# A change to a kernel

A Trainium2 kernel in Tile. Each change is traced through the code before it is run; then its result is given, and at the end why.

## The inputs

From the reference program:

~~~python
D_MODEL = 1024
BATCH = 1
SEQ = 256
DEPTH = 2
N_MIXERS = 2
N_POOL_GROUPS = 4
POOL_GROUP = D_MODEL // N_POOL_GROUPS
POOL_WINDOWS = (2, 4, 8, 16)
N_HEADS = 16
QK_NOPE = 64
QK_ROPE = 32
V_HEAD = 64
Q_LORA = D_MODEL // 4
KV_LORA = D_MODEL // 8
ROPE_THETA = 10000.0
D_FF = 11 * D_MODEL // 4
Q_BLOCK = 128
EPS = 1e-6
N_MOD = 9
N_POOL_LAYERS = (DEPTH + 1) // 2
N_MLA_LAYERS = DEPTH // 2
ATTN_SCALE = (QK_NOPE + QK_ROPE) ** -0.5
DEPTH_2 = 1
CONV_DIM = 512
CONV_WIDTH = 3
NSA_HEADS = 8
NSA_KV_GROUPS = 2
NSA_HPG = NSA_HEADS // NSA_KV_GROUPS
NSA_HEAD_DIM = 64
NSA_DIM = NSA_HEADS * NSA_HEAD_DIM
CMP_LEN = 32
CMP_STRIDE = 16
CMP_HIDDEN = 256
SLC_LEN = 64
SLC_TOPN = 8
SLC_FORCE_BONUS = 1e6
WINDOW = 512
NSA_QBLOCK = 64
GDN_HEADS = 4
GDN_HEAD_DIM = 128
GDN_DIM = GDN_HEADS * GDN_HEAD_DIM
GDN_CONV = 4
GDN_CHUNK = 64
N_BRANCH = 3
BRANCH_DIM = 512
D_IN = 3 * CONV_DIM + NSA_DIM + 6 * NSA_KV_GROUPS * NSA_HEAD_DIM + 3 * NSA_HEADS + 4 * GDN_DIM + 2 * GDN_HEADS
def setup_inputs(seed=0):
    out = dict(first_inputs(seed))
    for name, value in second_inputs(seed + 1).items():
        if name != "x":
            out[name + "_2"] = value
    return out
def setup_inputs(seed=0):
    import zlib
    import numpy as np
    out = dict(_drawn_inputs(seed))
    spreads = {}
    factors = {'pool_b': 3.349,
     'mla_q_norm': 4.126,
     'norm_mix_2': 5.455,
     'nsa_qk_gain_2': 57.127,
     'cmp_pe_2': 64.0,
     'gdn_a_log_2': 3.159,
     'gdn_out_gain_2': 64.0,
     'b_gate_2': 24.499,
     'norm_ffn_2': 19.041,
     'b_router_group_2': 26.766,
     'b_router_expert_2': 57.524,
     'cmp_w1_2': 3.42,
     'cmp_w2_2': 3.11}
    for name, (base, spread) in spreads.items():
        noise = np.random.default_rng([zlib.crc32(name.encode()), seed]).standard_normal(out[name].shape)
        drawn = base * np.exp(spread * noise) if base else spread * noise
        out[name] = __import__('jax').numpy.asarray(drawn.astype(out[name].dtype))
    for name, factor in factors.items():
        out[name] = (out[name] * factor).astype(out[name].dtype)
    return out
~~~

## The kernel

This version passes the check below. Parts that the changes do not touch are left out, as marked.

~~~python
import math
from contextlib import ExitStack, contextmanager
import numpy as np
import concourse.bass as bass
import concourse.tile as tile
from concourse import mybir
F32 = mybir.dt.float32
F32R = mybir.dt.float32r
I32 = mybir.dt.int32
AF = mybir.ActivationFunctionType
OP = mybir.AluOpType
AX = mybir.AxisListType
PSUM = bass.MemoryType.PSUM
S, D, FF = 256, 1024, 2816
KT = D // 128
EPS = 1e-6
class Core:
# ... lines 18 to 30 left out
    def pool(self, ctx, name, bufs=1, **kw):
        return ctx.enter_context(self.tc.tile_pool(name=name, bufs=bufs, reuse_waits="tile", **kw))
    def ring(self, ctx, tag, raw, split, side=None):
        pool = self.pool(ctx, "ring" + tag, side=side)
        for use, n in (("raw", raw), ("whi", split), ("wlo", split)):
            if n:
                self.rings[use].append((pool, n))
                self.turn[use] = 0
        ctx.callback(self.unring, pool)
    def unring(self, pool):
        for use in self.rings:
            self.rings[use] = [z for z in self.rings[use] if z[0] is not pool]
            self.turn[use] = 0
    def slot(self, use):
        which = sorted(((j + 0.5) / n + 1e-6 * i, i) for i, (_, n) in enumerate(self.rings[use]) for j in range(n))
        pool, n = self.rings[use][which[self.turn[use] % len(which)][1]]
        self.turn[use] += 1
        shape, dt = ([128, 2048], F32) if use == "raw" else ([128, 1024], F32R)
        return pool.tile(shape, dt, name=use, tag=use, bufs=n)
    def banks(self, ctx, tag, **n):
        self.nbank = n
        self.ps = ctx.enter_context(self.tc.tile_pool(name="ps" + tag, bufs=1, space=PSUM, reuse_waits="tile"))
    def bank(self, use):
        return self.ps.tile([128, 512], F32, name=use, tag=use, bufs=self.nbank[use])
    def acc(self):
        return self.bank("mm")
    def tp(self):
        return self.bank("tp")
    def small(self, n, name):
        return self.work.tile([128, n], F32, name=name, tag="small", bufs=24)
# ... lines 61 to 75 left out
        raw = self.slot("raw")
# ... lines 77 to 79 left out
    def weight(self, src, shape, raw=None):
        raw = self.load(src, shape) if raw is None else raw.rearrange("p (a b) -> p a b", a=shape[0])
# ... lines 82 to 92 left out
        mm = self.nc.tensor.matmul
        mm(out, xh, wh, start=start, stop=False)
        mm(out, xh, wl, start=False, stop=False)
        mm(out, xl, wh, start=False, stop=stop)
# ... lines 97 to 99 left out
    def vectors(self, name, parts):
# ... lines 101 to 104 left out
        at, sl = 0, []
# ... lines 106 to 110 left out
        t = self.tp()
# ... lines 112 to 115 left out
class Ada:
# ... lines 117 to 131 left out
        self.at = 0
# ... lines 133 to 146 left out
    def piece(self, l, s, v, j):
# ... lines 148 to 150 left out
        raw = k.ada.tile([128, 2, D], F32, name="araw", tag="araw", bufs=2)
        nc.sync.dma_start(raw, a["ada_w"][l].rearrange("(p j) n -> p j n", j=8)[:, 2 * j:2 * j + 2, vec * D:(vec + 1) * D])
        if j == 0:
            self.acc = k.ada.tile([128, D], F32, name="aacc", bufs=2)
        for i in range(2):
            c = self.c[:, 2 * j + i:2 * j + i + 1]
            if j == 0 and i == 0:
                nc.vector.tensor_scalar_mul(self.acc, raw[:, i, :], c)
            else:
                nc.vector.scalar_tensor_tensor(self.acc, raw[:, i, :], c, self.acc, op0=OP.mult, op1=OP.add)
        if j < 3:
            return
        if v < 2:
            p = k.tp()
            for m in range(KT):
                nc.tensor.matmul(p[:, m:m + 1], self.acc[:, m * 128:(m + 1) * 128], k.ones[:, 0:1], start=True, stop=True)
# ... lines 167 to 171 left out
        else:
            b = k.ada.tile([1, D], F32, name="brow", bufs=1)
            nc.sync.dma_start(b, a["ada_b"][l:l + 1, vec * D:(vec + 1) * D])
            nc.vector.tensor_add(self.acc[0:1, :], self.acc[0:1, :], b)
            r = k.ada.tile([128, D], F32, name="modg")
            nc.sync.dma_start(r, a["norm_g"][l, 2 * s + 1:2 * s + 2, :].partition_broadcast(128))
            for h in range(2):
                p = k.tp()
                nc.tensor.matmul(p, k.ones, self.acc[:, h * 512:(h + 1) * 512], start=True, stop=True)
# ... lines 181 to 183 left out
def norm_t(k, x):
    nc = k.nc
    y = k.work.tile([128, D], F32, name="y", bufs=2)
# ... lines 187 to 191 left out
def modulate(k, t, y, A, B, into=None):
# ... lines 193 to 198 left out
    for q in range(2):
        p = k.tp()
        h = k.work.tile([128, 4, 128], F32, name="hfull", tag="silu")
# ... lines 202 to 215 left out
def residual(k, x, halves, G, weight):
    nc = k.nc
    ss = k.small(2, "ss2")
    us = [k.work.tile([128, 512], F32, name="res_u", tag="silu") for h in range(2)]
# ... lines 220 to 229 left out
def ffn(k, ada, x, l, s, which):
    nc, a = k.nc, k.a
    w_in = a["ffn_w_in"][l, which].rearrange("(k p) f -> p k f", p=128)
# ... lines 233 to 248 left out
    def load(i):
        kind, c, g, k0, nk, w = pieces[i]
        if kind == "in":
            f0 = g * FF + c * 512
            loaded[i] = k.weight(w_in[:, k0:k0 + nk, f0:f0 + w], (nk, w))
        else:
            loaded[i] = k.weight(w_out[:, k0:k0 + 2, :], (2, D))
    def step(t, i):
# ... lines 257 to 259 left out
        if kind == "in":
# ... lines 261 to 263 left out
            if k0 == 0:
                st[g] = k.acc()
# ... lines 266 to 268 left out
            if k0 + nk == KT and g == 1:
                sl = k.work.tile([128, 512], F32, name="silu", bufs=2)
                nc.scalar.activation(sl[:, :w], st[0][:, :w], AF.Silu)
                nc.vector.tensor_mul(sl[:, :w], sl[:, :w], st[1][:, :w])
                p = k.tp()
# ... lines 274 to 278 left out
        else:
            if k0 == 0:
                st["o"] = [k.acc(), k.acc()]
# ... lines 282 to 302 left out
def pool(k, ada, x):
# ... lines 304 to 306 left out
    G = ada.need(0, 1, 2)
# ... lines 308 to 313 left out
    for m in range(KT):
        p = k.acc()
# ... lines 316 to 323 left out
    for t in range(2):
        halves = []
        for h in range(2):
            p = k.acc()
# ... lines 328 to 353 left out
def mla(k, ada, x):
    nc, a = k.nc, k.a
    A, B = ada.need(1, 1, 1), ada.need(1, 1, 0)
    G = ada.need(1, 1, 2)
# ... lines 358 to 363 left out
    w_in = a["mla_w_in"][0].rearrange("(k p) f -> p k f", p=128)
    ws = [k.weight(w_in[:, 4 * q:4 * q + 4, :], (4, 416)) for q in range(2)]
    cT = [k.mix.tile([128, 3, S], F32R, name=f"cT{z}") for z in "hl"]
    kr = k.mix.tile([128, S], F32, name="kr")
    for t in range(2):
        p = k.acc()
# ... lines 370 to 380 left out
        q = k.tp()
# ... lines 382 to 393 left out
    for t in range(2):
        for h in range(2):
            p = k.acc()
# ... lines 397 to 400 left out
    o = [k.work.tile([128, 16, 64], F32, name=f"o{t}", tag="y") for t in range(2)]
    den = [k.mix.tile([128, 16], F32, name=f"den{t}") for t in range(2)]
    wq, qT, kT = {}, {}, {}
    def keys(c):
# ... lines 405 to 409 left out
        for h in range(2):
            p = k.acc()
# ... lines 412 to 417 left out
    def queries(c, t):
        sl = slice(t * 128, (t + 1) * 128)
        p = k.acc()
# ... lines 421 to 429 left out
    def queries_t(c, t, qr):
        sl = slice(t * 128, (t + 1) * 128)
        pt = k.tp()
# ... lines 433 to 435 left out
    def scores(c, t, h):
        sl = slice(t * 128, (t + 1) * 128)
        p = k.bank("sc")
# ... lines 439 to 447 left out
    def turn(e):
        pt = k.tp()
# ... lines 450 to 454 left out
    def values(c, t, h, eT):
        po = k.bank("po")
        for i in range(2):
            hd = 4 * c + 2 * h + i
            for j in range(2):
                z = (2 * i + j) * 128
                nc.tensor.matmul(po[:, i * 64:(i + 1) * 64], eT[:, z:z + 128], v[:, j, hd * 64:hd * 64 + 64], start=j == 0, stop=j == 1)
        hd = 4 * c + 2 * h
        r = k.small(2, "rden")
        nc.vector.reciprocal(r, den[t][:, hd:hd + 2])
        nc.vector.tensor_mul(o[t][:, hd:hd + 2, :], po[:, :128].rearrange("p (i d) -> p i d", i=2),
                             r.rearrange("p (i o) -> p i o", o=1).to_broadcast([128, 2, 64]))
    keys(0)
    qr = [queries(0, t) for t in range(2)]
    for t in range(2):
        queries_t(0, t, qr[t])
    units = [(c, t, h) for c in range(4) for t in range(2) for h in range(2)]
    E_, T_ = {}, {}
    for n in range(len(units) + 2):
        if n < len(units):
            E_[n] = scores(*units[n])
            c, t, h = units[n]
            if c < 3:
                i = n % 4
                if i == 0:
                    keys(c + 1)
                elif i == 3:
                    queries_t(c + 1, 0, qr[0])
                    queries_t(c + 1, 1, qr[1])
                else:
                    qr[i - 1] = queries(c + 1, i - 1)
        if 1 <= n <= len(units):
            T_[n - 1] = turn(E_.pop(n - 1))
        if n >= 2:
            values(*units[n - 2], T_.pop(n - 2))
    w_o = a["mla_w_o"][0].rearrange("(k p) n -> p k n", p=128)
    oT = []
    for t in range(2):
        oh = k.mix.tile([128, KT, 128], F32R, name=f"oh{t}", tag=f"hh{t}")
        ol = k.mix.tile([128, KT, 128], F32R, name=f"ol{t}", tag=f"hl{t}")
        of = o[t].rearrange("p h d -> p (h d)")
        for q in range(2):
            p = k.tp()
            for i in range(4):
                nc.tensor.transpose(p[:, i * 128:(i + 1) * 128], of[:, (4 * q + i) * 128:(4 * q + i + 1) * 128], k.ident)
            k.split(oh[:, 4 * q:4 * q + 4, :], ol[:, 4 * q:4 * q + 4, :], p.rearrange("p (a b) -> p a b", a=4))
        oT.append((oh, ol))
    out = [[k.acc(), k.acc()] for t in range(2)]
    for m in range(KT):
        if m % 2 == 0:
            ws = k.weight(w_o[:, m:m + 2, :], (2, D))
        wh, wl = ws[m % 2]
        for t in range(2):
            for h in range(2):
                cl = slice(h * 512, (h + 1) * 512)
# ... lines 510 to 515 stand in the diff
def mid(v, n):
    return v.rearrange("p (o m) -> p o m", o=1).to_broadcast([v.shape[0], n, v.shape[1]])
class Hybrid:
    def __init__(self, k, x, moe):
        self.k, self.x, self.moe = k, x, moe
        nc, a = k.nc, k.a
        self.w_in = a["w_in_2"][0].rearrange("(k p) f -> p k f", p=128)
        vt, sl = k.vectors("v2", [
            a["norm_mix_2"].rearrange("o (m p) -> (o m) p", p=128),
            a["b_gate_2"].rearrange("o (m p) -> (o m) p", p=128),
            a["conv_a_w_2"].rearrange("o j (m p) -> (o j m) p", p=128),
            a["gdn_conv_w_2"].rearrange("o j (m p) -> (o j m) p", p=128),
        ])
        self.nmix, self.bg, self.cva, self.cvg = (vt[:, z] for z in sl)
        self.norm()
    def con(self, name, shape):
        t = self.p.tile(shape, F32, name=name)
        self.k.nc.scalar.dma_start(t, self.k.a[name])
        return t
    def row(self, name, src, n):
        t = self.p.tile([128, n], F32, name=name)
        self.k.nc.scalar.dma_start(t, src.partition_broadcast(128))
        return t
    def norm(self):
        k = self.k
# ... lines 541 to 550 stand in the diff
                k.mm3(p[:, j * S:(j + 1) * S], wh[:, j * 128:(j + 1) * 128], wl[:, j * 128:(j + 1) * 128],
                      self.h[0][:, m, :], self.h[1][:, m, :], m == 0, m == KT - 1)
        return p
    def tok(self, c0, n):
        k = self.k
        ps = [k.acc(), k.acc()]
        for q in range(2):
            ws = k.weight(self.w_in[:, 4 * q:4 * q + 4, c0:c0 + n], (4, n))
            for t in range(2):
                sl = slice(t * 128, (t + 1) * 128)
                for i in range(4):
                    m = 4 * q + i
                    k.mm3(ps[t][:, :n], self.h[0][:, m, sl], self.h[1][:, m, sl], *ws[i], m == 0, m == KT - 1)
        return ps
    def conv(self, out, src, w, j0, width, blocks):
        nc = self.k.nc
        nc.vector.tensor_scalar_mul(out, src, w[:, (width - 1) * blocks + j0:(width - 1) * blocks + j0 + 1])
        for d in range(1, width):
            c = (width - 1 - d) * blocks + j0
            nc.vector.scalar_tensor_tensor(out[:, d:], src[:, :S - d], w[:, c:c + 1], out[:, d:], op0=OP.mult, op1=OP.add)
    def l2(self, ss, n, eps_n, mul=1.0):
        return self.k.rms(ss, eps_n, mul, cols=n)
    def gdn_in(self):
        k = self.k
        nc, a = k.nc, k.a
        self.qkv = self.p.tile([128, 12, S], F32, name="qkv")
        for b in (4, 6, 8, 10, 0, 2):
            p = self.feat(self.w_in, 2840 + b * 128)
            for j in range(2):
                self.conv(self.qkv[:, b + j, :], p[:, j * S:(j + 1) * S], self.cvg, b + j, 4, 12)
            z = self.qkv[:, b:b + 2, :]
            nc.scalar.activation(z, z, AF.Silu)
        self.sz = [self.p.tile([128, 512], F32, name=f"sz{t}") for t in range(2)]
        self.beta = self.p.tile([128, 2, 4], F32, name="beta")
        self.g = self.p.tile([128, 2, 4], F32, name="g")
        u = self.p.tile([128, 2, 4], F32, name="ua")
        p0 = self.tok(4376, 260)
        for t in range(2):
            nc.scalar.activation(self.sz[t][:, :260], p0[t][:, :260], AF.Silu)
        p1 = self.tok(4636, 260)
        al = self.row("a_log", a["gdn_a_log_2"], 4)
        dt = self.row("dt_bias", a["gdn_dt_bias_2"], 4)
        for t in range(2):
            nc.scalar.activation(self.sz[t][:, 260:], p1[t][:, :252], AF.Silu)
            nc.vector.tensor_add(u[:, t, :], p1[t][:, 256:260], dt)
            nc.scalar.activation(self.beta[:, t, :], p1[t][:, 252:256], AF.Sigmoid)
        ea = self.p.tile([128, 4], F32, name="ea")
        nc.scalar.activation(ea, al, AF.Exp)
        m = self.p.tile([128, 2, 4], F32, name="um")
        nc.vector.scalar_tensor_tensor(m, u, -1.0, u, op0=OP.mult, op1=OP.max)
        e = self.p.tile([128, 2, 4], F32, name="ue")
        nc.scalar.activation(e, m, AF.Exp, scale=-1.0)
        d = self.p.tile([128, 2, 4], F32, name="ud")
        nc.vector.tensor_scalar_add(d, e, 2.0)
        nc.vector.reciprocal(d, d)
        nc.vector.tensor_mul(e, e, d)
# ... lines 607 to 623 left out
    def gp(self):
        return self.k.bank("gp").rearrange("p (h d) -> p h d", h=4)
# ... lines 626 to 628 left out
    def gdn_prep(self, t):
        k = self.k
        nc = k.nc
        mm, tr = nc.tensor.matmul, nc.tensor.transpose
# ... lines 633 to 635 left out
        p = self.gp()
# ... lines 637 to 642 left out
        p = self.gp()
# ... lines 644 to 650 left out
        pk = self.gp()
        self.four(lambda h: tr(pk[:, h, :], q[:, 4 + h, sl], k.ident))
        sq = k.work.tile([128, 4, 128], F32, name="gsq", tag="junk", bufs=1)
# ... lines 654 to 656 left out
        sq2 = k.work.tile([128, 4, 128], F32, name="gsq2", tag="y")
        nc.scalar.activation(sq2, q[:, 0:4, sl], AF.Square)
        p = self.gp()
# ... lines 660 to 672 left out
        p = self.gp()
# ... lines 674 to 676 left out
        p = self.gp()
# ... lines 678 to 680 left out
        p = self.gp()
# ... lines 682 to 687 left out
        p = self.gp()
# ... lines 689 to 691 left out
        p = self.gp()
        self.four(lambda h: mm(p[:, h, :], knT[:, h, :], q[:, h, sl], start=True, stop=True))
        at = self.g4("attnT", "attnT")
# ... lines 695 to 697 left out
        for i in range(1, 6):
            C = self.g4("C", "gc")
            nc.gpsimd.tensor_mul(C, MT, mid(self.lev[:, i, :], 4))
            p = self.gp()
# ... lines 702 to 704 left out
            p1 = self.gp()
            self.four(lambda h: mm(p1[:, h, :], W[:, h, :], X[:, h, :], start=True, stop=True))
            X2 = self.g4("X")
            if i < 5:
                p2 = self.gp()
# ... lines 710 to 716 left out
        pv = self.gp()
# ... lines 718 to 720 left out
        p = self.gp()
        self.four(lambda h: mm(p[:, h, :], X[:, h, :], vb[:, h, :], start=True, stop=True))
        u = self.g4("u", "u")
        nc.scalar.copy(u, p)
        p = self.gp()
        self.four(lambda h: mm(p[:, h, :], ke[:, h, :], X[:, h, :], start=True, stop=True))
        wT = self.g4("wT", "wT")
        nc.scalar.copy(wT, p)
        return dict(er=er, kd=kd, at=at, qd=qd, u=u, wT=wT, rq=rq)
    def gdn_scan(self, t, d):
        k = self.k
        nc = k.nc
        mm = nc.tensor.matmul
        o = self.g4("o")
        for j in range(2):
            r = slice(64 * j, 64 * j + 64)
            first, last = t == 0 and j == 0, t == 1 and j == 1
            st = self.state
            if first:
                vn = d["u"]
            else:
                p = self.gp()
                self.four(lambda h: mm(p[r, h, :], d["wT"][:, h, r], st[:, h, :], start=True, stop=True))
                vn = self.g4("vn")
                nc.vector.tensor_sub(vn[r], d["u"][r], p[r])
            if not last:
                ps = self.gp()
                self.four(lambda h: mm(ps[:, h, :], d["kd"][r, h, :], vn[r, h, :], start=True, stop=True))
                new = self.g4("state", "state")
                for h in range(4):
                    if first:
                        nc.vector.tensor_copy(new[:, h, :], ps[:, h, :])
                    else:
                        nc.vector.scalar_tensor_tensor(new[:, h, :], st[:, h, :], d["er"][:, h, 64 * j + 63:64 * j + 64], ps[:, h, :],
                                                       op0=OP.mult, op1=OP.add)
                self.state = new
            po = self.gp()
            for h in range(4):
                if not first:
                    mm(po[r, h, :], d["qd"][:, h, r], st[:, h, :], start=True, stop=False)
                mm(po[r, h, :], d["at"][r, h, r], vn[r, h, :], start=first, stop=True)
            nc.vector.tensor_mul(o[r], po[r], b3(d["rq"][r, :], 128))
        sq = k.work.tile([128, 4, 128], F32, name="gsq", tag="junk", bufs=1)
        ss = k.small(4, "sso")
        nc.scalar.activation(sq, o, AF.Square)
        nc.vector.tensor_reduce(ss, sq, axis=AX.X, op=OP.add)
        rn = k.rms(ss, 128.0, cols=4)
        nc.vector.tensor_mul(o, o, b3(rn, 128))
        nc.vector.tensor_mul(o, o, mid(self.gain, 4))
        nc.vector.tensor_mul(o, o, self.sz[t].rearrange("p (h e) -> p h e", h=4))
        self.to_feat(self.yT[2], t, o.rearrange("p h e -> p (h e)"))
    def to_feat(self, dst, t, y):
        k = self.k
        p = k.tp()
        for m in range(4):
            k.nc.tensor.transpose(p[:, m * 128:(m + 1) * 128], y[:, m * 128:(m + 1) * 128], k.ident)
        sl = slice(t * 128, (t + 1) * 128)
        k.split(dst[0][:, :, sl], dst[1][:, :, sl], p.rearrange("p (a b) -> p a b", a=4))
    def short_conv(self):
# ... lines 780 to 794 stand in the diff
        k = self.k
# ... lines 796 to 802 stand in the diff
        k = self.k
        nc, a = k.nc, k.a
        mm, tr = nc.tensor.matmul, nc.tensor.transpose
        rows = self.p.tile([128, 128], F32, name="gr")
        nc.gpsimd.memset(rows, 0.0)
        for i in range(2):
            nc.scalar.dma_start(rows[0:4, i * 64:(i + 1) * 64], a["nsa_qk_gain_2"][0])
        nc.scalar.dma_start(rows[32:64, :], a["cmp_pe_2"].rearrange("o k (j l) d -> (o k j) (l d)", l=2))
        p = k.tp()
        tr(p[:, 0:64], rows[0:64, :], k.ident[0:64, 0:64])
        self.qg = self.p.tile([128, 4], F32, name="qg")
        nc.vector.tensor_copy(self.qg, p[:, 0:4])
        pe = self.p.tile([128, 2, 16], F32, name="pe")
        nc.vector.tensor_copy(pe, p[:, 32:64].rearrange("p (k j) -> p k j", k=2))
        qs = self.p.tile([128, 1], F32, name="qs")
        nc.vector.tensor_scalar_mul(qs, self.qg[:, 0:1], 0.125)
        self.qT = self.p.tile([128, 4, S], F32, name="nqT")
        pq = self.tok(1536, 512)
        for t in range(2):
            v = pq[t].rearrange("p (h d) -> p h d", h=8)
            self.heads(v, 8, t, lambda z, t=t: self.q_out(z, t, qs))
        self.kT = self.p.tile([128, 4, S], F32, name="nkT")
        self.v = self.p.tile([128, 2, 2, 128], F32, name="nv")
        self.ng = self.p.tile([128, 2, 24], F32, name="ng")
        U2 = self.p.tile([128, 4, S], F32, name="U2")
        p1 = self.tok(2048, 512)
        for t in range(2):
            c = self.p.tile([128, 4, 2, 64], F32, name="ucm", tag="hw", bufs=2)
            src = p1[t][:, 0:256].rearrange("p (k d) -> p k d", k=4)
            for i in range(2):
                nc.scalar.copy(c[:, :, i, :], src)
            nc.scalar.copy(self.v[:, t, 0, :], p1[t][:, 384:512])
            p = k.tp()
            for m in range(4):
                tr(p[:, m * 128:(m + 1) * 128], c[:, m].rearrange("p i d -> p (i d)"), k.ident)
            pv = p.rearrange("p (m s) -> p m s", m=4)
            nc.vector.tensor_copy(U2[0:64, :, t * 128:(t + 1) * 128], pv[0:64])
            if t == 0:
                nc.vector.tensor_copy(U2[64:128, :, 0:127], pv[64:128, :, 1:128])
            else:
                nc.vector.tensor_copy(U2[64:128, :, 127:255], pv[64:128])
            self.heads(p1[t][:, 256:384].rearrange("p (h d) -> p h d", h=2), 2, t, lambda z, t=t: self.k_out(z, t, 0))
        p2 = self.tok(2560, 280)
        for t in range(2):
# ... lines 847 to 853 stand in the diff
        sq = self.p.tile([128, n, 64], F32, name="hsq", tag="hw", bufs=2)
        nc.scalar.activation(sq, v, AF.Square)
        ss = k.small(n, "hss")
        nc.vector.tensor_reduce(ss, sq, axis=AX.X, op=OP.add)
        rn = k.rms(ss, 64.0, cols=n)
        z = self.p.tile([128, n, 64], F32, name="hz", tag="hw2", bufs=2)
        nc.vector.tensor_mul(z, v, b3(rn, 64))
        out(z)
    def q_out(self, z, t, qs):
        k = self.k
        p = k.tp()
        zf = z.rearrange("p h d -> p (h d)")
        for m in range(4):
            k.nc.tensor.transpose(p[:, m * 128:(m + 1) * 128], zf[:, m * 128:(m + 1) * 128], k.ident)
        k.nc.scalar.mul(self.qT[:, :, t * 128:(t + 1) * 128], p.rearrange("p (m s) -> p m s", m=4), qs)
    def k_out(self, z, t, kind):
        k = self.k
        nc = k.nc
        d = self.p.tile([128, 2, 2, 64], F32, name="kdup", bufs=2)
        nc.gpsimd.tensor_copy(d[:, :, 0, :], z)
        nc.gpsimd.tensor_copy(d[:, :, 1, :], z)
        p = k.tp()
        for m in range(2):
            nc.tensor.transpose(p[:, m * 128:(m + 1) * 128], d[:, m].rearrange("p i d -> p (i d)"), k.ident)
        nc.vector.tensor_scalar_mul(self.kT[:, 2 * kind:2 * kind + 2, t * 128:(t + 1) * 128],
                                    p[:, :256].rearrange("p (m s) -> p m s", m=2), self.qg[:, 2 + kind:3 + kind])
    def compress(self, U2, pe):
        k = self.k
        nc, a = k.nc, k.a
        mm, tr = nc.tensor.matmul, nc.tensor.transpose
        w1 = a["cmp_w1_2"][0].rearrange("k (j p) f -> k p j f", p=128)
        w2 = self.p.tile([128, 2, 2, 64], F32, name="cw2")
        nc.scalar.dma_start(w2.rearrange("p k j d -> p (k j) d"), a["cmp_w2_2"][0].rearrange("k (j p) d -> p (k j) d", p=128))
        self.kcT = self.p.tile([128, 2, 32], F32, name="kcT")
        nc.gpsimd.memset(self.kcT, 0.0)
        self.vbd = self.p.tile([128, 8, 64], F32, name="vbd")
        rep = self.con("rep", [32, 128])
        bdm = self.con("bdm", [128, 8])
        for kd in range(2):
            R = self.p.tile([128, 16, 32], F32, name="R", bufs=2)
            nc.gpsimd.memset(R, 0.0)
            for g in range(2):
                base = U2[:, 2 * kd + g, :]
                src = bass.AP(base.tensor, base.offset, [list(base.ap[0]), [2, 16], [16, 15]])
                nc.gpsimd.tensor_copy(R[:, :, 16 * g:16 * g + 15], src)
            nc.gpsimd.tensor_copy(R[:, :, 31:32], pe[:, kd, :].rearrange("p (j o) -> p j o", o=1))
            ph = k.acc()
            for q in range(2):
                wv = k.load(w1[kd, :, 8 * q:8 * q + 8, :], (8, 256))
                if q == 0:
                    w0 = wv
            for fb in range(2):
                for j in range(16):
                    w = (w0 if j < 8 else wv)[:, j % 8, fb * 128:(fb + 1) * 128]
                    mm(ph[:, fb * 32:(fb + 1) * 32], w, R[:, j, :], start=j == 0, stop=j == 15)
# ... lines 909 to 913 left out
            po = k.tp()
# ... lines 915 to 917 left out
            if kd == 0:
# ... lines 919 to 926 left out
                p = k.tp()
# ... lines 928 to 931 left out
            else:
                nc.vector.tensor_copy(c[:, 0, :], po[0:32, 0:64])
                p = k.tp()
# ... lines 935 to 942 left out
    def nsa_attn(self, t):
        k = self.k
        nc = k.nc
        mm, tr = nc.tensor.matmul, nc.tensor.transpose
# ... lines 947 to 949 left out
        pc = k.acc()
        for b in range(4):
            mm(pc[:, b * 32:(b + 1) * 32], self.qT[:, b, sl], self.kcT[:, b // 2], start=True, stop=True)
        sc = self.p.tile([128, 8, 16], F32, name="sc", bufs=2)
        nc.vector.tensor_add(sc, pc[:, :128].rearrange("p (h n) -> p h n", h=8), self.amc[:, t])
# ... lines 955 to 957 left out
        nc.scalar.activation(sc, sc, AF.Exp)
        nc.vector.tensor_reduce(den[:, 0, :], sc, axis=AX.X, op=OP.add)
        p = k.tp()
        tr(p[:, :128], sc.rearrange("p h n -> p (h n)"), k.ident)
        pcT = self.p.tile([128, 128], F32, name="pcT")
        nc.scalar.copy(pcT, p[:, :128])
        po = [k.acc(), k.acc()]
        for h in range(8):
            r = slice((h % 2) * 64, (h % 2) * 64 + 64)
            g = h // 4
            p = k.bank("gp")
            pv = p.rearrange("p (k s) -> p k s", k=2)[:, :, :nk]
            for kd in range(2):
                mm(pv[:, kd, :], self.qT[r, h // 2, sl], self.kT[r, 2 * kd + g, :nk], start=True, stop=True)
            s = self.p.tile([128, 2, S], F32, name="ns", bufs=2)
            nc.vector.scalar_tensor_tensor(s[:, :, :nk], mid(self.dm[:, t, :nk], 2), SLOPES[h], pv, op0=OP.mult, op1=OP.add)
            mx = k.small(2, "nmx")
            nc.vector.tensor_reduce(mx, s[:, :, :nk], axis=AX.X, op=OP.max, negate=True)
            for kd in range(2):
                nc.scalar.activation(s[:, kd, :nk], s[:, kd, :nk], AF.Exp, bias=mx[:, kd:kd + 1], accum_out=den[:, 1 + kd, h:h + 1])
            pt = k.tp()
            for kd in range(2):
                for j in range(t + 1):
                    z = ((t + 1) * kd + j) * 128
                    tr(pt[:, z:z + 128], s[:, kd, j * 128:(j + 1) * 128], k.ident)
            sT = self.p.tile([128, 512], F32, name="nsT", bufs=2)
            nc.vector.tensor_copy(sT[:, :2 * nk], pt[:, :2 * nk])
            for kd in range(2):
                for j in range(t + 1):
                    z = ((t + 1) * kd + j) * 128
                    mm(po[kd][:, h * 64:(h + 1) * 64], sT[:, z:z + 128], self.v[:, j, kd, g * 64:(g + 1) * 64], start=j == 0, stop=j == t)
        rd = self.p.tile([128, 3, 8], F32, name="nrd", bufs=2)
        nc.vector.reciprocal(rd, den)
        nc.vector.tensor_mul(rd, rd, self.ng[:, t, :].rearrange("p (b h) -> p b h", b=3))
        nc.vector.tensor_scalar_mul(rd[:, 0, :], rd[:, 0, :], self.vc[:, t:t + 1])
        y = k.work.tile([128, 8, 64], F32, name="yn", tag="y")
        w = self.p.tile([128, 8, 64], F32, name="ynw", bufs=2)
        hd = lambda z: z.rearrange("p (h d) -> p h d", h=8)
        nc.vector.tensor_mul(y, hd(po[0]), b3(rd[:, 1, :], 64))
        nc.vector.tensor_mul(w, hd(po[1]), b3(rd[:, 2, :], 64))
        nc.gpsimd.tensor_add(y, y, w)
        pcv = k.acc()
        mm(pcv, pcT, self.vbd.rearrange("p h d -> p (h d)"), start=True, stop=True)
        w = self.p.tile([128, 8, 64], F32, name="ynw2", tag="ynw", bufs=2)
        nc.vector.tensor_mul(w, hd(pcv), b3(rd[:, 0, :], 64))
        nc.vector.tensor_add(y, y, w)
        self.to_feat(self.yT[1], t, y.rearrange("p h d -> p (h d)"))
    def branch(self, r):
        k = self.k
        nc, a = k.nc, k.a
        w = a["w_branch_2"][0].rearrange("r (k p) d -> r p k d", p=128)
        m = self.gt[:, 0:KT, :]
        if r == 1:
            self.mh = [k.mix.tile([128, KT, S], F32R, name=f"M{z}", tag=f"H{z}") for z in "hl"]
            mh = self.mh
# ... lines 1013 to 1019 stand in the diff
                        k.mm3(p[:, j * S:(j + 1) * S], ws[i][0][:, cl], ws[i][1][:, cl], self.yT[r][0][:, i, :], self.yT[r][1][:, i, :],
                              i == 0, i == 3)
                d = 4 * c + 2 * b
                pv = p.rearrange("p (j s) -> p j s", j=2)
                gt = self.gt[:, r * 8 + d:r * 8 + d + 2, :]
                nc.vector.tensor_mul(gt, pv, gt)
                if r:
                    nc.gpsimd.tensor_add(m[:, d:d + 2, :], m[:, d:d + 2, :], gt)
                if r == 1:
                    k.split(mh[0][:, d:d + 2, :], mh[1][:, d:d + 2, :], m[:, d:d + 2, :])
    def merge(self):
        k = self.k
        nc, a = k.nc, k.a
        mh = self.mh
        w_out = a["w_out_2"][0].rearrange("(k p) n -> p k n", p=128)
        out = [[k.acc(), k.acc()] for t in range(2)]
        for q in range(4):
            ws = k.weight(w_out[:, 2 * q:2 * q + 2, :], (2, D))
            for t in range(2):
                sl = slice(t * 128, (t + 1) * 128)
                for h in range(2):
                    cl = slice(h * 512, (h + 1) * 512)
                    for j in range(2):
                        i = 2 * q + j
                        k.mm3(out[t][h], mh[0][:, i, sl], mh[1][:, i, sl], ws[j][0][:, cl], ws[j][1][:, cl], i == 0, i == KT - 1)
                    if q == 3:
                        with k.tc.high_priority(2000):
                            nc.vector.tensor_add(self.x[t][:, cl], self.x[t][:, cl], out[t][h])
    def run(self):
        k = self.k
        tc = k.tc
        self.yT = [[k.mix.tile([128, 4, S], F32R, name=f"yT{r}{z}") for z in "hl"] for r in range(3)]
        self.gt = k.mix.tile([128, 24, S], F32, name="gt")
# ... lines 1053 to 1072 stand in the diff
class Moe:
    def __init__(self, k, ctx, x):
        self.k, self.ctx, self.x = k, ctx, x
        a = k.a
        self.wg = a["w_expert_gate_2"][0].rearrange("e (p k) f -> e p k f", p=128)
        self.wu = a["w_expert_up_2"][0].rearrange("e (p k) f -> e p k f", p=128)
        self.wd = a["w_expert_down_2"][0].rearrange("e (p k) d -> e p k d", p=128)
    def con(self, name, shape):
        t = self.early.tile(shape, F32, name=name)
        self.k.nc.scalar.dma_start(t, self.k.a[name])
        return t
    def prefetch(self):
        k = self.k
        nc, a = k.nc, k.a
        self.early = k.pool(self.ctx, "early", side="right")
        self.ahead = [self.early.tile([128, 2048], F32, name="raw", tag="raw", bufs=4) for i in range(4)]
        for i, raw in enumerate(self.ahead):
            w = (self.wg, self.wu)[i // 2]
            nc.sync.dma_start(raw.rearrange("p (a b) -> p a b", a=4), w[0][:, 4 * (i % 2):4 * (i % 2) + 4, :])
        self.mc = self.con("moe_rows", [128, 36 + 2 * CAP])
        self.lt = self.con("ltri", [128, 128])
        self.fold = self.con("fold", [128, 64])
        self.wr = self.early.tile([128, KT, 36], F32, name="wr")
        nc.scalar.dma_start(self.wr[:, :, 0:4], a["w_router_group_2"][0].rearrange("(p k) g -> p k g", p=128))
        nc.scalar.dma_start(self.wr[:, :, 4:36], a["w_router_expert_2"][0].rearrange("(p k) g -> p k g", p=128))
        self.br = self.early.tile([128, 36], F32, name="br")
        nc.scalar.dma_start(self.br[:, 0:4], a["b_router_group_2"].partition_broadcast(128))
        nc.scalar.dma_start(self.br[:, 4:36], a["b_router_expert_2"].partition_broadcast(128))
        gain = self.early.tile([128, KT], F32, name="gcol")
        nc.scalar.dma_start(gain, a["norm_ffn_2"].rearrange("o (p k) -> (o p) k", p=128))
        nc.vector.tensor_mul(self.wr, self.wr, b3(gain, 36))
    def norm(self):
        k = self.k
        nc = k.nc
        self.h = []
        gain = self.p.tile([128, D], F32, name="fgain", tag="yh", bufs=3)
        nc.scalar.dma_start(gain, k.a["norm_ffn_2"].partition_broadcast(128))
        self.L = self.p.tile([128, 2, 36], F32, name="L")
        ys, xT, ss, rs = [], [], [], []
        for t in range(2):
            xk = self.x[t].rearrange("p (f k) -> p k f", k=KT)
            xT.append(self.p.tile([128, KT, 128], F32, name="mxT", tag="xg", bufs=2))
            for q in range(2):
                z = k.acc()
                for i in range(4):
                    nc.tensor.transpose(z[:, i * 128:(i + 1) * 128], xk[:, 4 * q + i, :], k.ident)
                (nc.scalar.copy, nc.vector.tensor_copy)[q](xT[t][:, 4 * q:4 * q + 4, :], z.rearrange("p (a b) -> p a b", a=4))
        for t in range(2):
            ss.append(k.small(1, "ss"))
            sq = self.p.tile([128, D], F32, name="msq", tag="yh", bufs=3)
            nc.scalar.activation(sq, self.x[t], AF.Square, accum_out=ss[t])
            rs.append(k.rms(ss[t], D))
        for t in range(2):
            ys.append(self.p.tile([128, D], F32, name="my", tag="yl", bufs=3))
            nc.gpsimd.tensor_mul(ys[t], self.x[t], gain)
            p = k.tp()
# ... lines 1129 to 1139 left out
    def route(self):
# ... lines 1141 to 1197 left out
        p = k.acc()
        mm = nc.tensor.matmul
# ... lines 1200 to 1211 left out
    def dispatch(self, R, n):
        k = self.k
        nc = k.nc
        mm = nc.tensor.matmul
        xg = self.p.tile([128, n, KT, 128], F32R, name="xg", bufs=2)
        S_ = []
# ... lines 1218 to 1221 left out
        for m in range(KT):
            p = k.acc()
# ... lines 1224 to 1234 left out
    def gates(self, S_, G, n):
        k = self.k
        gs = self.p.tile([128, n], F32, name="gs", bufs=2)
        p = k.tp()
        for i in range(n):
            for t in range(2):
                k.nc.tensor.matmul(p[:, i:i + 1], S_[t][:, i, :].bitcast(F32), G[:, t, i:i + 1], start=t == 0, stop=t == 1)
        k.nc.vector.tensor_copy(gs, p[:, :n])
        return gs
    def back(self, S_, i):
        k = self.k
        p = k.tp()
# ... lines 1247 to 1255 left out
    def up(self, src, x):
        k = self.k
        nc = k.nc
        mm = nc.tensor.matmul
        pa = [k.acc(), k.acc()]
# ... lines 1261 to 1271 left out
    def glu(self, sg, su):
        k = self.k
        nc = k.nc
        mm = nc.tensor.matmul
        pt = k.tp()
# ... lines 1277 to 1288 left out
    def down(self, wd, hT, gs):
        k = self.k
        nc = k.nc
        mm = nc.tensor.matmul
        py = [k.acc(), k.acc()]
# ... lines 1294 to 1315 left out
    def combine(self, ys, C_):
        k = self.k
        nc = k.nc
        for t in range(2):
            for h in range(2):
                cl = slice(h * 512, (h + 1) * 512)
                p = k.acc()
# ... lines 1323 to 1326 left out
    def rest(self):
        k = self.k
        nc, tc = k.nc, k.tc
        for c in range(1, S // CAP):
            R = self.keep.tile([128, 2, 32], F32, name="Rc")
            G = self.keep.tile([128, 2, 32], F32, name="Gc")
            nc.vector.tensor_scalar_sub(R, self.R, float(c * CAP))
            nc.vector.tensor_copy(G, self.G)
            with tc.For_i(0, 32, 1) as e:
                xg, S_ = self.dispatch(R[:, :, 0:1], 1)
                gs, c = self.gates(S_, G[:, :, 0:1], 1), self.back(S_, 0)
# ... lines 1338 to 1343 left out
    def all(self):
# ... lines 1345 to 1349 left out
        def slots(b):
            if b < 16:
                g[b] = self.gates(D_[b][1], self.G[:, :, 2 * b:2 * b + 2], 2)
# ... lines 1353 to 1356 left out
              with k.tc.issue_after(self.end.ins) if e == 0 else ExitStack(), k.tc.issue_after(self.exp.ins) if e == 0 else ExitStack():
                U[e] = self.up((self.wg[e], self.wu[e]), D_[e // 2][0][:, e % 2])
            if e == 0:
                slots(0)
            if 1 <= e <= 32:
                i = e - 1
                Y[i] = self.down(self.wd[i], T.pop(i), g[i // 2][:, i % 2:i % 2 + 1])
            if e < 32:
                T[e] = self.glu(*U.pop(e))
            if e % 2 == 0:
                disp(e // 2 + 1)
                slots(e // 2 + 1)
            if e >= 3 and e % 2:
                b = (e - 3) // 2
                self.combine([Y.pop(2 * b), Y.pop(2 * b + 1)], C_.pop(b))
    def run(self, ctx):
        k = self.k
        tc = k.tc
        k.rings["raw"].append((self.early, 4))
        k.ring(ctx, "3", 0, 2)
        self.keep = k.pool(ctx, "keep")
        with ExitStack() as c:
            self.p = k.pool(c, "moe")
            self.split, pre = [], []
            for i in range(NPRE):
                z = self.piece(None)
                pre.append(z)
            self.split = pre
            with tc.high_priority(2000):
                self.norm()
                self.route()
            self.all()
        most = k.nc.values_load(self.cmax[0:1, 0:1], min_val=0, max_val=S)
        with tc.If(most > CAP):
            with tc.tile_pool(name="rest", bufs=1) as self.p:
                self.rest()
UPTO = 99
START = 0
def body(ctx, tc, a):
    k = Core(ctx, tc, a)
    nc = k.nc
    x = [k.const.tile([128, D], F32, name=f"x{t}") for t in range(2)]
    def load_x(t):
        nc.sync.dma_start(x[t], a["x"][0, t * 128:(t + 1) * 128, :])
    if START > 5:
        load_x(0)
        load_x(1)
    done = lambda: [nc.sync.dma_start(a["out"][0, t * 128:(t + 1) * 128, :], x[t]) for t in range(2)]
    k.ring(ctx, "", 2, 6)
    with ExitStack() as c1:
        k.ring(c1, "1", 1, 2)
        k.work = k.pool(c1, "work1", bufs=2)
        if START < 6:
            first(c1, k, x, load_x)
    if UPTO <= 5:
# ... lines 1412 to 1418 stand in the diff
            Hybrid(k, x, moe).run()
        else:
            moe.prefetch()
    if UPTO <= 6:
        return done()
    with ExitStack() as c3:
        k.banks(c3, "3", mm=6, tp=2)
        k.work = k.pool(c3, "work3", bufs=2)
        moe.run(c3)
    done()
def first(ctx, k, x, load_x):
    tc, a = k.tc, k.a
    k.ada = ctx.enter_context(tc.tile_pool(name="ada", bufs=2))
    @contextmanager
    def phase(name, **n):
        with ExitStack() as c:
            k.banks(c, name, **(n or dict(mm=6, tp=2)))
            k.mix = c.enter_context(tc.tile_pool(name=name, bufs=1, reuse_waits="tile"))
            yield
    with phase("ffn_a"):
        k.norm_g, _ = k.vectors("norm_g", [a["norm_g"].rearrange("l v (m p) -> (l v m) p", p=128)])
        ada = Ada(k)
        ada.step(2)
        load_x(0)
        ada.step(2)
        load_x(1)
        ada.step(4)
        ffn(k, ada, x, 0, 0, 0)
    if UPTO <= 0:
        return
    with phase("pool"):
        pool(k, ada, x)
    if UPTO <= 1:
        return
    with phase("ffn_b"):
        ffn(k, ada, x, 0, 2, 1)
        ffn(k, ada, x, 1, 0, 0)
    if UPTO <= 3:
        return
    with phase("mla", mm=2, sc=2, po=2, tp=2):
        mla(k, ada, x)
    if UPTO <= 4:
        return
    with phase("ffn_c"):
        ffn(k, ada, x, 1, 2, 1)
_INS = ["x", "c", "ada_w", "ada_b", "norm_g", "ffn_w_in", "ffn_w_out", "pool_w", "pool_b", "pool_scale",
        "mla_w_in", "mla_q_norm", "mla_kv_norm", "mla_w_uq", "mla_w_uk", "mla_w_uv", "mla_w_o",
        "norm_mix_2", "w_in_2", "conv_a_w_2", "nsa_qk_gain_2", "cmp_pe_2", "cmp_w1_2", "cmp_w2_2", "gdn_conv_w_2", "gdn_a_log_2",
        "gdn_dt_bias_2", "gdn_out_gain_2", "w_branch_2", "w_gate_2", "b_gate_2", "w_out_2",
        "norm_ffn_2", "w_router_group_2", "b_router_group_2", "w_router_expert_2", "b_router_expert_2",
        "w_expert_gate_2", "w_expert_up_2", "w_expert_down_2"]
def constants():
    c = {"ident": np.eye(128, dtype=np.float32)}
    band = np.zeros((S, 4, S), np.float32)
    t = np.arange(S)
# ... lines 1474 to 1483 left out
    same = i // 64 == j // 64
# ... lines 1485 to 1526 left out
~~~

## The check

Each version is built for the chip and then run in the instruction-level simulator with its race detector on. The run must end, and the outputs must be finite and agree with the reference within bounds. A version can fail by a data race, a semaphore race, a deadlock, NaN or inf, wrong values, a read of memory that it has not written, or a refusal by the build. The simulator fills memory that was never written with NaN and refuses most reads of bytes that still belong to an earlier tile. Tile gives a tile its slot at its first write; tiles of one tag take their slots in the order in which the code first writes them, while other ready work may be reordered; a deadlock over slots is found when the kernel is built.

## Change 1, to the kernel above

~~~diff
--- before.py
+++ after.py
@@ -510,6 +510,7 @@
                 k.mm3(out[t][h], oT[t][0][:, m, :], oT[t][1][:, m, :], wh[:, cl], wl[:, cl], m == 0, m == KT - 1)
     for t in range(2):
         residual(k, x[t], out[t], G, 1.0)
+LOW = 3000
 SLOPES = [2.0 ** -(h + 1) for h in range(8)]
 def b3(v, n):
     return v.rearrange("p (m o) -> p m o", o=1).to_broadcast([v.shape[0], v.shape[1], n])
@@ -541,10 +542,10 @@
         self.h = [k.mix.tile([128, KT, S], F32R, name=f"H{z}") for z in "hl"]
         for t in range(2):
             modulate(k, t, norm_t(k, self.x[t]), self.nmix, None, self.h)
-    def feat(self, w, c0, acc=None):
+    def feat(self, w, c0, use="mm"):
         k = self.k
         ws = k.weight(w[:, :, c0:c0 + 256], (KT, 256))
-        p = acc or k.acc()
+        p = k.bank(use)
         for j in range(2):
             for m in range(KT):
                 wh, wl = ws[m]
@@ -780,15 +781,15 @@
         k = self.k
         nc = k.nc
         for b in (0, 2):
-            cc = k.work.tile([128, 2, S], F32, name="cc", tag="y")
-            pc = self.feat(self.w_in, 512 + b * 128)
+            cc = k.work.tile([128, 2, S], F32, name="cc", tag="silu")
+            pc = self.feat(self.w_in, 512 + b * 128, "fl")
             nc.scalar.copy(cc, pc.rearrange("p (j s) -> p j s", j=2))
-            px = self.feat(self.w_in, 1024 + b * 128)
+            px = self.feat(self.w_in, 1024 + b * 128, "fl")
             nc.vector.tensor_mul(cc, cc, px.rearrange("p (j s) -> p j s", j=2))
-            y = k.work.tile([128, 2, S], F32, name="yc", tag="y")
+            y = k.work.tile([128, 2, S], F32, name="yc", tag="silu")
             for j in range(2):
                 self.conv(y[:, j, :], cc[:, j, :], self.cva, b + j, 3, 4)
-            pb = self.feat(self.w_in, b * 128)
+            pb = self.feat(self.w_in, b * 128, "fl")
             nc.vector.tensor_mul(y, y, pb.rearrange("p (j s) -> p j s", j=2))
             k.split(self.yT[0][0][:, b:b + 2, :], self.yT[0][1][:, b:b + 2, :], y)
     def gates(self, r):
@@ -796,7 +797,7 @@
         nc, a = k.nc, k.a
         w = a["w_gate_2"][0].rearrange("(k p) f -> p k f", p=128)
         for c in range(4 * r, 4 * r + 4):
-            p = self.feat(w, c * 256)
+            p = self.feat(w, c * 256, "fl")
             for j in range(2):
                 nc.scalar.activation(self.gt[:, 2 * c + j, :], p[:, j * S:(j + 1) * S], AF.Sigmoid, bias=self.bg[:, 2 * c + j:2 * c + j + 1])
     def nsa_in(self):
@@ -847,7 +848,7 @@
             self.heads(p2[t][:, 0:128].rearrange("p (h d) -> p h d", h=2), 2, t, lambda z, t=t: self.k_out(z, t, 1))
             nc.scalar.copy(self.v[:, t, 1, :], p2[t][:, 128:256])
             nc.scalar.activation(self.ng[:, t, :], p2[t][:, 256:280], AF.Sigmoid)
-        self.compress(U2, pe)
+        return U2, pe
     def heads(self, v, n, t, out):
         k = self.k
         nc = k.nc
@@ -1013,7 +1014,7 @@
         for c in range(2):
             ws = k.weight(w[r, :, :, c * 512:(c + 1) * 512], (4, 512))
             for b in range(2):
-                p = k.acc()
+                p = k.bank("fl")
                 for j in range(2):
                     cl = slice((2 * b + j) * 128, (2 * b + j + 1) * 128)
                     for i in range(4):
@@ -1053,20 +1054,25 @@
         with tc.tile_pool(name="gdn", bufs=1, reuse_waits="tile", side="right") as self.p:
             self.gdn_consts()
             self.gdn_in()
+            with tc.high_priority(-LOW):
+                self.short_conv()
+                self.gates(0)
             for t in range(2):
                 self.gdn_scan(t, self.gdn_prep(t))
-            self.short_conv()
-            self.gates(0)
-            self.gates(1)
         with tc.tile_pool(name="nsa", bufs=1, reuse_waits="tile", side="right") as self.p:
             self.nsa_consts()
-            self.nsa_in()
+            U2, pe = self.nsa_in()
+            with tc.high_priority(-LOW):
+                self.gates(1)
+            self.compress(U2, pe)
+            with tc.high_priority(-LOW):
+                self.gates(2)
+                self.branch(0)
+                self.branch(2)
             for t in range(2):
                 self.nsa_attn(t)
         self.moe.prefetch()
-        self.gates(2)
-        for r in (0, 2, 1):
-            self.branch(r)
+        self.branch(1)
         self.merge()
 CAP = 64
 NPRE = 2
@@ -1412,7 +1418,7 @@
         return done()
     moe = Moe(k, ctx, x)
     with ExitStack() as c2:
-        k.banks(c2, "2", mm=4, tp=2, gp=2)
+        k.banks(c2, "2", mm=2, fl=2, tp=2, gp=2)
         k.work = k.pool(c2, "work2", bufs=2)
         k.mix = k.pool(c2, "hybrid")
         if START < 7:
~~~

### Trace

**1. The diff, hunk by hunk.**
- `LOW = 3000`: a new module constant, used only by `run`.
- `feat(self, w, c0, use="mm")`: the argument `acc` goes, and the bank now comes from `k.bank(use)`.
- `short_conv`: `cc` and `yc` move from tag "y" to tag "silu" of the work pool; three `feat` calls take tag "fl".
- `gates`: its `feat` takes "fl".
- `nsa_in`: ends with `return U2, pe` in place of `self.compress(U2, pe)`.
- `branch`: `p` comes from `k.bank("fl")`.
- `run`: `short_conv`, `gates(0)`, `gates(2)`, `branch(0)` and `branch(2)` move earlier and `gates(1)` moves behind `nsa_in`, all under `tc.high_priority(-LOW)`; `compress` is called from `run`; `branch(1)` stays just before `merge`.
- `k.banks(c2, "2", mm=2, fl=2, tp=2, gp=2)`: "mm" drops from 4 banks to 2, and "fl" is new with 2.

**2. PSUM total and names.** Each bank tile is [128, 512] fp32, which is 2 KiB per partition. The sum is 2+2+2+2 = 8 banks, the eight that the Trainium skill's PSUM page gives. `self.nbank[use]` has the key "fl" while c2 is open. Every "fl" user (`short_conv`, `gates`, `branch`) runs inside `Hybrid.run`, so no lookup misses. `feat` in `gdn_in` passes no third argument and keeps "mm". The printed calls never pass `acc=`.

**3. `short_conv` on "silu".** The pool is `work2` with `bufs=2`. For b=0, `cc` and `y` fill both slots. For b=2, `cc` needs the first `cc` released, whose last reader is `conv`. The new `y` needs the first `y` released, whose last reader is `k.split`. Neither waits on a later tile. Both shapes are 512 fp32 per partition, the size of `hfull` under the same tag, so space does not grow. `conv` writes all of `out` with `tensor_scalar_mul` before the partial updates, so no column is unwritten. "fl" holds `pc`, `px`, `pb` in turn, and each is read before its second successor needs the slot. This closes.

**4. Moved reads.** `gates(0)` and `gates(1)` read `self.h` and write `gt[:, 0:8]` and `gt[:, 8:16]`; `gates(2)` writes `gt[:, 16:24]`. `branch(0)` reads `yT[0]`, which `short_conv` wrote, and `gt[:, 0:8]`, which `gates(0)` wrote. `branch(2)` reads `yT[2]`, written by `to_feat` in `gdn_scan`, and adds into `m`. Both stand after their writers in the code. `branch(1)` is still last and reads `yT[1]` after both `nsa_attn` calls. The tile `M` with tag `H` takes over the slots of `self.h` after `gates(2)`, the last reader in code order. `U2` and `pe` live in the "nsa" pool, still open at `self.compress(U2, pe)`. No name is read before it is written.

**5. "mm" with two slots: the users with up to two live.** `tok` takes `ps = [k.acc(), k.acc()]`, exactly two, and they are evacuated before the next `tok` needs them. In `nsa_attn`, `pc` takes slot 0, `po[0]` slot 1, `po[1]` slot 0 once `nc.vector.tensor_add(sc, pc[...]...)` has read `pc`, and `pcv` slot 1 once the `tensor_mul` into `y` has read `po[0]`. `compress` takes one `ph` at a time. No cycle arises in these.

**6. "mm" with two slots: `merge`.** `merge` is not in the diff, and still has

`out = [[k.acc(), k.acc()] for t in range(2)]`

That is four "mm" tiles, each accumulated over q = 0..3 and read only under `if q == 3:`. In the passing version `mm=4` gives each a bank. Now there are two. The first writes come in the order out[0][0], out[0][1], out[1][0], out[1][1], all at q=0. The third needs out[0][0] or out[0][1] released, and the only reader of each is `nc.vector.tensor_add(self.x[t][:, cl], ..., out[t][h])` at q=3.

Could the scheduler run all of t=0 first and t=1 after? Ready work may be reordered, so out[0][*] could go through q = 0, 1, 2, 3 ahead of out[1][*]. The test is whether the weights of all four q can be resident at once.

**7. Does `mla` refute this?** `mla` uses the same four-accumulator form under `phase("mla", mm=2, sc=2, po=2, tp=2)` and passes. There each weight is `(2, D)`, 2048 columns, and `slot` gives a "whi" or "wlo" tile of [128, 1024], so one weight takes two of each; four weights take 8 of each. The rings open there are `k.ring(ctx, "", 2, 6)` and `k.ring(c1, "1", 1, 2)`: 6 + 2 = 8 split slots. All eight fit, t=0 can finish, and then t=1 runs. So the form needs eight split slots when only two banks exist.

**8. Split slots at `merge`.** `merge` runs inside c2, after c1 has closed. `ctx.callback(self.unring, pool)` removed ring "1" at that close. The `with ExitStack() as c2` block opens banks, `work2` and "hybrid", and no ring. Ring "3" (`k.ring(ctx, "3", 0, 2)`) opens only in `Moe.run`, after c2. `moe.prefetch` allocates "raw" tiles of its own and adds no split slot. So 6 "whi" and 6 "wlo" remain.

By hand: q=0 takes whi 0 and 1; q=1 takes 2 and 3; q=2 takes 4 and 5. q=3 needs two more, which are the slots of q=0's tiles. Those tiles are also operands of the t=1 matmuls of q=0, `k.mm3(out[1][h], mh[0][:, 0..1, sl], ..., ws[j][0][:, cl], ...)`, so they are not released until those run.

The chain is:
- the q=3 split waits for the q=0 weight tiles;
- those wait for the t=1, q=0 matmuls;
- those wait for a "mm" bank held by out[0][0] or out[0][1];
- those banks wait for the q=3 `tensor_add`;
- that waits for the q=3 matmuls of t=0, which read the q=3 split.

The cycle closes. Priority cannot break it, since each link is a data or slot dependency. The body of `weight` is partly left out, but the only split tile that `slot` hands out is 1024 columns wide, and 2048 columns of each part must be held.

**9. Remaining places.** `branch` weights `(4, 512)` also take two split tiles of each kind and free them after two "fl" tiles, without holding a bank across weights. The low-priority blocks share the ring with `tok`, but first writes follow code order, and code order is itself feasible up to `merge`.

**10. Weighing.** Steps 2 to 5 show no race, unwritten read or illegal operand. The finding of steps 6 to 8 holds on every schedule: four accumulators in two banks, with six split slots where eight are needed. The forecast is a deadlock over slots, found when the kernel is built.

Verdict before the run: it deadlocks (chance of passing: 4 in 100).

### Result

The version deadlocked.

~~~text
DeadlockException: Deadlock detected!
Tile raw_11807 (needed by I-11808, InstDMACopy from kernel.py::78) is waiting for a slot of tag 'raw' (without tag= or offset=, a tile's tag is its name) of pool 'early' (bufs=4); all of that tag's slots are held by raw_11111, raw_11112, raw_11113, raw_11114.
Tile mm_11274 (needed by I-11298, InstMatmult from kernel.py::94) is waiting for a slot of tag 'mm' (without tag= or offset=, a tile's tag is its name) of pool 'ps2' (bufs=2); all of that tag's slots are held by mm_11272, mm_11273.
Tile whi_11380 (needed by I-11382, InstTensorCopy from kernel.py::73) is waiting for a slot of tag 'whi' (without tag= or offset=, a tile's tag is its name) of pool 'ring' (bufs=6); all of that tag's slots are held by whi_11278, whi_11282, whi_11312, whi_11316, whi_11346, whi_11350.
Tile raw_11885 (needed by I-11886, InstDMACopy from kernel.py::78) is waiting for a slot of tag 'raw' (without tag= or offset=, a tile's tag is its name) of pool 'ring' (bufs=2); all of that tag's slots are held by raw_11378, raw_11825.
If the tiles on a line above must be live at the same time, raise bufs= for their tag or give some of them another tag.
  line 1530, in kernel: nc, arrays = build(inputs)
  line 1525, in build: with tile.TileContext(nc) as tc, ExitStack() as ctx:
~~~

## Trying a fix

Steps 6 to 8 found this fault. `mm_11272` and `mm_11273` hold both "mm" banks against `mm_11274`, the third accumulator of `merge`; the six held "whi" tiles block `whi_11380`, the fourth weight's. The two `raw` lines follow from that stall. The idle "fl" banks can hold `out[1]`.

~~~diff
--- before.py
+++ after.py
@@ -1034,5 +1034,5 @@
         mh = self.mh
         w_out = a["w_out_2"][0].rearrange("(k p) n -> p k n", p=128)
-        out = [[k.acc(), k.acc()] for t in range(2)]
+        out = [[k.bank(use), k.bank(use)] for use in ("mm", "fl")]
         for q in range(4):
             ws = k.weight(w_out[:, 2 * q:2 * q + 2, :], (2, D))
~~~

`out[0]` takes the two "mm" banks and `out[1]` the two "fl" banks, which `branch(1)` has released by then. Each weight can now be used by both halves and freed, so six split slots suffice. PSUM stays at eight banks and the shapes match. Other printed "mm" users keep at most two alive. What remains is a fault among the moved low-priority blocks, such as a race that the failed build hid; their code order looks sound. Chance of passing: 90 in 100.

The patched version passed the check.

The run confirms that the four accumulators of `merge` fit once two banks come from "fl"; it was not on a chip. It also tests the change's moved blocks, together rather than hunk by hunk. The patch cures the fault and keeps eight banks. It gives up no part of the change, though "fl" tiles in `merge` wait for those of `branch(1)`. "Other printed "mm" users keep at most two alive" fits c2: `mla` also declares four.

## Why change 1 failed

The rule comes from the message and the code's slot counts: accumulators that each fill a bank and are read only after the last weight need a bank each, unless the operand ring can hold all the weights that they share until the first accumulators finish. Before the change, `mm=4` gave every accumulator of `merge` its own bank, so its six split slots could be reused from weight to weight.

The trace in hindsight. The forecast of a deadlock was right, and for the right cause. Step 8 decided it: six split slots against eight, with the chain from the last weight to the bank and back. Step 7 also holds on recount: `mla` has two "mm" banks but 6 + 2 = 8 split slots, so its t=0 half can finish first. Step 8 leaned on the partly omitted body of `weight` for two tiles per part; the pairs of held "whi" ids bear that out. The result settles the doubt in step 6 whether reordering could save two banks. The failing version gave steps 3 to 5 no test on data, since no program was built; the patched version passed with those hunks in place.

To carry over. When a change lowers the `bufs` of an accumulator tag, look for every user of that tag, including unedited ones, that holds more tiles than remain across a loop of loads. Then count whether the operand ring can hold all of that loop's weights at once.
